# A change to a kernel

A Trainium2 kernel in Tile. Each change is traced through the code before it is run; then its result is given, and at the end why.

## The inputs

From the reference program:

~~~python
D_MODEL = 2048
BATCH = 1
SEQ = 512
DEPTH = 1
HEAD_DIM = 64
N_HEADS_SWA = 16
N_KV_SWA = 4
N_HEADS_SB = 16
WINDOW = 128
BLOCK = 128
MEM_LEN = 256
N_HEADS_MEM = 4
HEAD_DIM_MEM = D_MODEL // N_HEADS_MEM
D_SWA = N_HEADS_SWA * HEAD_DIM
D_KV_SWA = N_KV_SWA * HEAD_DIM
D_SB = N_HEADS_SB * HEAD_DIM
D_MIX = D_SWA + D_SB
D_IN = D_SWA + 2 * D_KV_SWA + 3 * D_SB
D_FF = -(-8 * D_MODEL // (3 * 256)) * 256
ALPHA = (2.0 * DEPTH) ** 0.25
BETA = (8.0 * DEPTH) ** -0.25
LN_EPS = 1e-5
RMS_EPS = 1e-6
kernel_name = "hymba_swa_sink_stickbreak_deepnorm_layer"
_first_inputs = setup_inputs
_narrow_inputs = setup_inputs
~~~

The reference program's inputs, by name, type and shape:

~~~text
x: float32 [1, 512, 2048]
mem: float32 [1, 256, 2048]
w_in: float32 [1, 2048, 4608]
sinks: float32 [1, 16]
g_swa: float32 [1, 1024]
g_sb: float32 [1, 1024]
w_o: float32 [1, 2048, 2048]
ln1_g: float32 [1, 2048]
ln1_b: float32 [1, 2048]
w_q_mem: float32 [1, 2048, 2048]
w_kv_mem: float32 [1, 2048, 4096]
w_o_mem: float32 [1, 2048, 2048]
ln2_g: float32 [1, 2048]
ln2_b: float32 [1, 2048]
w_gate_up: float32 [1, 2048, 11264]
w_down: float32 [1, 5632, 2048]
ln3_g: float32 [1, 2048]
ln3_b: float32 [1, 2048]
~~~

## The kernel

This version passes the check below. Parts that the changes do not touch are left out, as marked.

~~~python
from contextlib import ExitStack
import numpy as np
import concourse.bass as bass
import concourse.tile as tile
from concourse import mybir
from concourse._compat import with_exitstack
F32 = mybir.dt.float32
F32R = mybir.dt.float32r
AF = mybir.ActivationFunctionType
ALU = mybir.AluOpType
AX = mybir.AxisListType
P = 128
S = 512
D = 2048
NCH = D // P
NT = S // P
M = 256
FF = 5632
NFT = FF // P
ALPHA = 2.0 ** 0.25
# ... lines 21 to 33 stand in the diff
@with_exitstack
def layer(ctx, tc, io, out):
    nc = tc.nc
    ctx.enter_context(nc.allow_non_contiguous_dma(reason="layout"))
    ctx.enter_context(tc.manual_schedule(engines={mybir.EngineType.PE, mybir.EngineType.SP}))
    PS = bass.MemoryType.PSUM
# ... lines 40 to 50 stand in the diff
    def mtile(shape, name, dt=F32R):
        return pm.tile(shape, dt, tag="m", name=name)
    def ttile(role, shape, name, dt=F32):
# ... lines 54 to 61 stand in the diff
        return ps.tile([P, 2, 512], F32, tag="z", name=name, bufs=2)
    def ps_lin(name):
        return ps.tile([P, 512], F32, tag="lin", name=name, bufs=2)
    def ps_tr(name):
        return ps.tile([P, 512], F32, tag="tr", name=name)
    def ps_av(name):
        return ps.tile([P, 512], F32, tag="av", name=name)
    def four_banks(i, name):
        if i % 2 == 0:
            a, b = ps_z(f"{name}a"), ps_z(f"{name}b")
            return [a[:, 0], b[:, 0], a[:, 1], b[:, 1]]
        return [ps_lin(f"{name}a"), ps_lin(f"{name}b"), ps_tr(f"{name}c"), ps_av(f"{name}d")]
    def split(hi, lo, src):
        nc.scalar.copy(hi, src)
        return nc.vector.tensor_tensor(lo, src, f32(hi), op=ALU.subtract)
    def urgent(f, *args, **kw):
        with tc.high_priority():
            f(*args, **kw)
    def stage(src, name):
        st = pw.tile([P, 1024], F32, tag="ws", name=f"{name}s")
        nc.sync.dma_start(st, src)
        return st
    def unit(src, name):
        st = stage(src, name)
        hi = pw.tile([P, 1024], F32R, tag="wh", name=f"{name}h")
        lo = pw.tile([P, 1024], F32R, tag="wl", name=f"{name}l")
        latest[0] = split(hi, lo, st).ins
        return hi, lo
    latest = [None]
    def mm3(acc, lhs, rhs, first, last):
        lh, ll = lhs
        rh, rl = rhs
        nc.tensor.matmul(acc, lh, rh, start=first, stop=False)
        nc.tensor.matmul(acc, lh, rl, start=False, stop=False)
        nc.tensor.matmul(acc, ll, rh, start=False, stop=last)
# ... lines 97 to 101 left out
    def at(pair, *idx):
        return pair[0][idx], pair[1][idx]
    ALL = slice(None)
    def cs(i, w):
        return slice(i * w, (i + 1) * w)
    nc.scalar.preload_act_table_set("natural_log_exp_and_others")
    ident = const.tile([P, P], F32, name="ident")
# ... lines 109 to 130 left out
    for nb in range(2):
        acc = four_banks(nb, f"v{nb}")
        for u in range(8):
            if nb == 0 and u == 0:
                st, ws = pw.tile([P, 2, 512], F32, tag="ws", name="x0s"), pw.tile([P, 1024], F32, tag="ws", name="wvb0s")
                w = pw.tile([P, 1024], F32R, tag="wh", name="wvb0h"), pw.tile([P, 1024], F32R, tag="wl", name="wvb0l")
# ... lines 137 to 142 left out
            elif nb == 0:
                st = stage(io["xT"][u], f"x{u}").rearrange("p (c n) -> p c n", c=2)
# ... lines 145 to 155 left out
    acc = four_banks(0, "va")
# ... lines 157 to 165 left out
    def project(key, src, scale):
        name = key[0] + str(key[1])
        acc = ps_lin(f"pj{name}")
# ... lines 169 to 174 left out
        hl = gtile([P, 2, 512], name, F32R)
# ... lines 176 to 183 left out
    def load_mem():
        mh = [xtile(0, [P, 8, M], f"mh{i}") for i in range(2)]
        ml = [xtile(0, [P, 8, M], f"ml{i}") for i in range(2)]
        for u in range(4):
            st = stage(io["memT"][u], f"mem{u}").rearrange("p (c n) -> p c n", c=4)
# ... lines 189 to 203 left out
    def mem_values():
        load_mem()
        th = [xtile(1, [P, 8, M], f"mvh{i}") for i in range(2)]
# ... lines 207 to 210 left out
    class Head:
        def __init__(self, i):
            self.i = i
            self.o = None
# ... lines 215 to 242 left out
    class Stick:
        def __init__(self, p, n, head, avs):
            self.p, self.n, self.head, self.avs = p, n, head, avs
            self.needs = [("kb", p), ("qb", p)]
# ... lines 247 to 272 left out
        def parts(self):
            p, n = self.p, self.n
            def turn(kk):
                if kk == 0:
                    self.pth = ttile(2, [P, 1024], f"pbh{p}_{n}", F32R)
                    self.ptl = ttile(3, [P, 1024], f"pbl{p}_{n}", F32R)
                nn = min(2, n + 1 - kk)
                tr = ps_tr(f"trb{p}_{n}_{kk}")
                for i in range(nn):
                    for h in range(2):
                        nc.tensor.transpose(tr[:, cs(2 * i + h, P)], self.a[:, h, cs(kk + i, P)], ident)
                sl = slice(kk * 256, (kk + nn) * 256)
                urgent(split, self.pth[:, sl], self.ptl[:, sl], tr[:, :nn * 256])
# ... lines 286 to 297 left out
    class Window:
        def __init__(self, j, st, head):
            self.j, self.st, self.head = j, st, head
            self.needs = [("ka", j // 4), ("qa", j)]
        def scores(self):
            j, st = self.j, self.st
# ... lines 304 to 310 left out
            s4 = s.rearrange("p h (b n) -> p (h b) n", b=2)
# ... lines 312 to 333 left out
        def parts(self):
            j, st = self.j, self.st
# ... lines 336 to 338 left out
            def turn(b):
                s = self.s
                if b == 0:
                    self.pth = ttile(2, [P, 1024], f"pah{j}_{st}", F32R)
                    self.ptl = ttile(3, [P, 1024], f"pal{j}_{st}", F32R)
                tr = ps_tr(f"tra{j}_{st}_{b}")
                for i in range(len(kts(b))):
                    for h in range(2):
                        nc.tensor.transpose(tr[:, cs(2 * i + h, P)], s[:, h, b * 256 + i * P:b * 256 + (i + 1) * P], ident)
                w = len(kts(b)) * 256
                urgent(split, self.pth[:, b * 512:b * 512 + w], self.ptl[:, b * 512:b * 512 + w], tr[:, :w])
# ... lines 350 to 360 left out
    class Filler:
        def __init__(self):
            self.todo = []
            self.done = 0
        def add(self, gen):
            self.todo.append(gen)
        def run(self, n):
            while n > 0 and self.todo:
                try:
                    next(self.todo[0])
                    n -= 1
                    self.done += 1
                except StopIteration:
                    self.todo.pop(0)
# ... lines 375 to 377 left out
        def drain(self):
            while self.todo:
                self.run(1)
    fill = Filler()
    steps = []
# ... lines 383 to 394 left out
    for key in steps[0].needs:
# ... lines 396 to 398 left out
    for i in range(len(steps) + LAG + 2):
        pieces = steps[i - LAG].parts() if 0 <= i - LAG < len(steps) else []
# ... lines 401 to 406 left out
    for k in range(0, len(plan), 6):
        lo = max(k - 1, 0)
# ... lines 409 to 412 left out
        for i, pieces in enumerate(window, lo):
            for key in (steps[i].needs if i < len(steps) else []) + (steps[i + 1].needs if i + 1 < len(steps) else []):
                fill.until(key)
            for piece in pieces:
                piece()
                n += 1
                fill.run(base + quanta * n // count - fill.done)
    fill.drain()
    kth = [mtile([P, 4, M], f"kth{i}") for i in range(4)]
    ktl = [gtile([P, 4, M], f"ktl{i}", F32R) for i in range(4)]
    def kt(c):
        return kth[c // 4][:, c % 4], ktl[c // 4][:, c % 4]
    mixh = [mtile([P, 2, 512], f"mixh{i}") for i in range(8)]
    mixl = [mtile([P, 2, 512], f"mixl{i}") if i < 2 else ttile((0, 2, 3)[i % 3], [P, 2, 512], f"mixl{i}", F32R)
            for i in range(8)]
    def load_mix(u):
        st = stage(mix_d[u], f"mix{u}").rearrange("p (c n) -> p c n", c=2)
        split(mixh[u], mixl[u], st)
    for i, _ in enumerate(mem_project(io["w_mk"], "mk", kt)):
        if i % 16 == 15:
# ... lines 433 to 442 stand in the diff
                yield io["w_o"][nb, u], f"wo{nb}_{u}"
        for h in range(4):
            for nb in range(4):
                for u in range(2):
                    yield io["w_mo"][nb, h, u], f"wmo{nb}_{h}_{u}"
        for hp in range(2):
            for i2 in range(8):
                for h in (2 * hp, 2 * hp + 1):
                    yield io["w_mq"][h, i2], f"wmq{h}_{i2}"
        for half in range(2):
            for pair in range(2):
# ... lines 454 to 486 stand in the diff
    def ycol(t, nb):
        return y[t][nb // 2][:, cs(nb % 2, 512)]
    def residual(t, nb, acc):
        urgent(nc.vector.scalar_tensor_tensor, ycol(t, nb), ycol(t, nb), ALPHA, acc, op0=ALU.mult, op1=ALU.add)
    stats = {}
    def bn(name, t, nb):
        if (name, t) not in stats:
            stats[name, t] = sm.tile([P, 4, 6], F32, tag="bst", name=f"{name}st{t}", bufs=4)
        nc.vector.bn_stats(stats[name, t][:, nb], ycol(t, nb))
    for nb in range(4):
        acc = four_banks(nb, f"wo{nb}")
        for u in range(8):
            w = next_unit()
            for c in range(2):
                for t in range(NT):
                    k = 2 * u + c
                    lhs = (mixh[u][:, c, cs(t, P)], mixl[u][:, c, cs(t, P)])
                    mm3(acc[t], lhs, at(w, ALL, cs(c, 512)), k == 0, k == 15)
            if nb == 0:
                nc.sync.dma_start(y[u % 4][u // 4], io["x_nat"][u % 4, u // 4])
        for t in range(NT):
            residual(t, nb, acc[t])
            bn("n1", t, nb)
    def load_gb(gname, bname, tile_of=gtile):
        g = [tile_of([P, 1024], f"{gname}{i}", F32) for i in range(2)]
        b = [tile_of([P, 1024], f"{bname}{i}", F32) for i in range(2)]
        for i in range(2):
            nc.sync.dma_start(g[i], io[gname][cs(i, 1024)].partition_broadcast(P))
            nc.sync.dma_start(b[i], io[bname][cs(i, 1024)].partition_broadcast(P))
        return g, b
    def measure(name, ts, nbs):
        for t in ts:
            for nb in nbs:
# ... lines 520 to 526 stand in the diff
        mv = sm.tile([P, 4], F32, tag="mv", name=f"{name}mv{t}", bufs=4)
        nc.vector.bn_aggr(mv[:, 0:2], stats[name, t])
        mu, v, r0, r1 = (mv[:, i:i + 1] for i in range(4))
        nc.vector.tensor_scalar_add(v, v, LN_EPS)
        nc.scalar.activation(r0, v, AF.Ln)
        nc.scalar.activation(r0, r0, AF.Exp, scale=-0.5)
        nc.vector.scalar_tensor_tensor(r1, r0, v, r0, op0=ALU.mult, op1=ALU.mult)
        nc.vector.tensor_scalar(r1, r1, -0.5, 1.5, op0=ALU.mult, op1=ALU.add)
        nc.vector.tensor_tensor(r0, r0, r1, op=ALU.mult)
        return mu, r0
    def normalise(t, mu, r0, gb, shared, to):
        g, b = gb
        if shared:
# ... lines 540 to 546 stand in the diff
                nc.gpsimd.tensor_tensor(yn, yn, gc, op=ALU.mult)
                nc.scalar.mul(yn, yn, r0)
                nc.gpsimd.tensor_tensor(yn, yn, bc, op=ALU.add)
                continue
            nc.vector.scalar_tensor_tensor(yn, yc, mu, gc, op0=ALU.subtract, op1=ALU.mult)
            yield
            nc.vector.scalar_tensor_tensor(yn, yn, r0, bc, op0=ALU.mult, op1=ALU.add)
            yield
    def transposed(name):
        hh, hl = {}, {}
        def put(t, nb, bank):
            if nb not in hh:
                hh[nb] = xtile(nb // 2, [P, 4, 512], f"{name}h{nb}")
                hl[nb] = xtile(nb // 2, [P, 4, 512], f"{name}l{nb}")
            tr = bank(f"{name}tr{t}_{nb}")
            for c in range(4):
                o = (nb % 2) * 512 + c * P
                nc.tensor.transpose(tr[:, cs(c, P)], y[t][nb // 2][:, o:o + P], ident)
            urgent(split, hh[nb][:, :, cs(t, P)], hl[nb][:, :, cs(t, P)], tr.rearrange("p (c n) -> p c n", c=4))
            yield
# ... lines 567 to 570 left out
    def free_bank(name):
        spare.append(spare.pop(0))
        return spare[-1](name)
    class Side(Filler):
        def run(self, n):
            if self.todo:
                with tc.issue_after(latest[0]):
                    super().run(n)
    side = Side()
    gb = load_gb("ln1_g", "ln1_b", mtile)
    put, hc = transposed("h1")
    for t in range(NT):
        to = [mtile([P, 1024], f"y{t}_{i}", F32) if t == 1 else ttile(t, [P, 1024], f"y{t}_{i}") for i in range(2)]
        side.add(layer_norm(t, "n1", gb, to=to))
    for nb in range(2):
# ... lines 586 to 588 left out
        for nb in range(4):
# ... lines 590 to 600 left out
    side.drain()
    for nb in range(2, 4):
# ... lines 603 to 605 left out
    def keys(hp, i2):
        name = f"kq{hp}_{i2}"
        banks = (ps_lin, ps_lin), (ps_tr, ps_av)
        acc = [bank(f"{name}_{i}") for i, bank in enumerate(banks[i2 % 2])]
        spare[:] = banks[1 - i2 % 2]
        kh, kl = mtile([P, 2, 512], f"{name}h"), mtile([P, 2, 512], f"{name}l")
# ... lines 612 to 622 left out
    def soft(hp, t, sc):
        sc = sc.rearrange("p (h m) -> p h m", h=2)
        pr = otile(f"pr{hp}_{t}").rearrange("p (h m) -> p h m", h=2)
        nm = sm.tile([P, 2], F32, tag="nm", name=f"mnm{hp}_{t}")
        rs = sm.tile([P, 2], F32, tag="rs", name=f"mrs{hp}_{t}")
        nc.vector.tensor_reduce(nm, sc, axis=AX.X, op=ALU.max)
# ... lines 629 to 633 left out
        nc.vector.tensor_tensor(pr, pr, rs.unsqueeze(2).to_broadcast([P, 2, M]), op=ALU.mult)
        def turn(tr):
            for i in range(2):
                for m in range(2):
                    nc.tensor.transpose(tr[:, cs(2 * i + m, P)], pr[:, i, cs(m, P)], ident)
            for i in range(2):
                h = 2 * hp + i
                if h not in pth:
                    pth[h], ptl[h] = mtile([P, 2, 512], f"pmh{h}"), mtile([P, 2, 512], f"pml{h}")
                urgent(split, pth[h][:, :, cs(t, P)], ptl[h][:, :, cs(t, P)],
                       tr[:, cs(i, 256)].rearrange("p (m n) -> p m n", m=2))
# ... lines 645 to 652 left out
    for hp in range(2):
        acc = four_banks(0, f"s{hp}")
        for i2 in range(8):
            following = keys(*divmod(8 * hp + i2 + 1, 8)) if (hp, i2) != (1, 7) else None
            if i2 < 7:
                scores(acc, i2, kq, range(NT))
            kq = following if i2 < 7 else kq
            if hp == 1 and i2 in (2, 3, 4, 5):
                turns.pop(0)((ps_lin if i2 % 2 else ps_tr)(f"ptr0_{i2}"))
        last, kq = kq, following
        done = {}
        for ts in ((0, 2), (1, 3)):
            scores(acc, 7, last, ts[:1])
            scores(acc, 7, last, ts[1:])
            done.update((t, soft(hp, t, acc[t])) for t in ts)
        turns += [done[t] for t in range(NT)]
# ... lines 669 to 675 stand in the diff
            spare[:] = [ps_tr, ps_av, ps_lin, ps_lin] if pair == 1 else [ps_z1]
            for h in range(4):
                for j in range(2):
                    nb = 2 * pair + j
                    w = next_unit()
                    if turns and 2 * h + j >= TURN:
                        turns.pop(0)(ps_z1(f"ptr1_{h}_{j}"))
                    for c in range(2):
                        for i in range(2):
                            mm3(acc[2 * i + j], pmem(h, c, 2 * half + i), at(w, ALL, cs(c, 512)),
                                h == 0 and c == 0, h == 3 and c == 1)
                    side.run(SIDE2)
            for i in range(2):
                for j in range(2):
                    t, nb = 2 * half + i, 2 * pair + j
                    residual(t, nb, acc[2 * i + j])
            side.add(measure("n2", (2 * half, 2 * half + 1), (2 * pair, 2 * pair + 1)))
# ... lines 693 to 792 stand in the diff
def _tiles_ws(w):
    k, n = w.shape
    return np.ascontiguousarray(w.reshape(k // 1024, 8, P, n // P, P).transpose(3, 0, 2, 1, 4)).reshape(
        n // P, k // 1024, P, 1024)
def _tiles_as(w):
    k, n = w.shape
    return np.ascontiguousarray(w.reshape(k // 256, 2, P, n // 512, 512).transpose(3, 0, 2, 1, 4)).reshape(
        n // 512, k // 256, P, 1024)
def _arrange(inp):
    a = {k: np.asarray(v) for k, v in inp.items()}
    x, mem = a["x"][0], a["mem"][0]
    w_in = a["w_in"][0]
    order = [a_head(j, half) for j in range(8) for half in range(2)]
    rows = np.concatenate([np.arange(h * 64, h * 64 + 64) for h in order])
    r = {}
# ... lines 808 to 810 left out
    r["w_qa"] = _tiles_ws(w_in[:, :1024][:, rows])
    r["w_ka"] = _tiles_ws(w_in[:, 1024:1280])
    r["w_va"] = np.ascontiguousarray(w_in[:, 1280:1536].reshape(4, 4, P, 256).transpose(0, 2, 1, 3)).reshape(4, P, 1024)
    r["w_qb"] = _tiles_ws(w_in[:, 1536:2560])
    r["w_kb"] = _tiles_ws(w_in[:, 2560:3584])
    r["w_vb"] = _tiles_as(w_in[:, 3584:4608])
    w_o = a["w_o"][0]
    r["w_o"] = _tiles_as(np.concatenate([w_o[:1024][rows], w_o[1024:]], axis=0))
    r["g_mix"] = np.ascontiguousarray(
        np.concatenate([a["g_swa"][0][rows], a["g_sb"][0]]).reshape(16, P).T)
    r["sinks"] = np.ascontiguousarray(a["sinks"][0][order])
    w_kv = a["w_kv_mem"][0]
    r["w_mk"] = _tiles_ws(w_kv[:, :D])
    r["w_mv"] = _tiles_ws(w_kv[:, D:])
    wq = a["w_q_mem"][0].T
# ... lines 826 to 833 stand in the diff
    bd = np.zeros((P, P), np.float32)
    bd[:64, :64] = bd[64:, 64:] = 1.0 / 64
    r["bd"] = bd
    q = np.arange(P)[:, None]
    kk = np.arange(256)[None]
    far = np.float32(1e30)
    d0, d1 = q - kk, q + P - kk
    dm0 = np.where(d0 >= 0, d0, far).astype(np.float32)
    dm1 = np.where((d1 >= 0) & (d1 < P), d1, far).astype(np.float32)
    r["dmt"] = np.ascontiguousarray(np.stack([dm0, dm1], axis=1))
    return r
def kernel(**inputs):
    import concourse.bacc as bacc
    from concourse.bass_utils import run_bass_kernel_spmd
    arrays = _arrange(inputs)
    nc = bacc.Bacc("TRN2", target_bir_lowering=False, num_devices=1)
    io = {k: nc.dram_tensor(f"in_{k}", v.shape, mybir.dt.from_np(v.dtype), kind="ExternalInput").ap()
# ... lines 851 to 856 left out
~~~

## The check

Each version is built for the chip and then run in the instruction-level simulator with its race detector on. The run must end, and the outputs must be finite and agree with the reference within bounds. A version can fail by a data race, a semaphore race, a deadlock, NaN or inf, wrong values, a read of memory that it has not written, or a refusal by the build. The simulator fills memory that was never written with NaN and refuses most reads of bytes that still belong to an earlier tile. Tile gives a tile its slot at its first write; tiles of one tag take their slots in the order in which the code first writes them, while other ready work may be reordered; a deadlock over slots is found when the kernel is built. The race detector takes semaphore waits and drains, with what follows from them, as order. Queue order serves between TensorE's matmuls and transposes, except in the row-tile case below; on another engine it does not order a compute instruction's write after an earlier compute instruction's read, whatever the distance. It also counts as data races, when nothing orders them, two engines on one PSUM bank and 32-partition quadrant, reads included; two matmuls from different row tiles of one tiling mode into one bank and quadrant; and two Pool instructions in which different Q7 cores both read or both write the same 16 partitions, the cores being counted from each operand's start partition. A wait on an engine's compute instruction covers its earlier compute instructions. Most reads of SBUF or PSUM bytes last written under another tensor's name are refused, padding included.

## Change 1, to the kernel above

~~~diff
--- before.py
+++ after.py
@@ -21,13 +21,15 @@
 LN_EPS = 1e-5
 RMS_EPS = 1e-6
 MEM_SCALE = 512.0 ** -0.5
-FF_CHUNKS = [6, 6, 5, 3, 2]
+NB = FF // 512
+DOWN = [8, 8, 6]
+EARLY = 3
+LOADS = 2
 LAG = 2
 SIDE = 2
 SIDE2 = 2
 SIDE3 = 2
 AHEAD = 2
-HALVED = 2
 TURN = 2
 def a_head(j, half):
     return 4 * (2 * (j // 4) + half) + j % 4
@@ -40,11 +42,15 @@
     const = ctx.enter_context(tc.tile_pool(name="const", bufs=1))
     px = ctx.enter_context(tc.tile_pool(name="px", bufs=4))
     pm = ctx.enter_context(tc.tile_pool(name="pm", bufs=14))
+    sm = ctx.enter_context(tc.tile_pool(name="sm", bufs=2))
     pt = ctx.enter_context(tc.tile_pool(name="pt", bufs=2))
     pg = ctx.enter_context(tc.tile_pool(name="pg", bufs=4))
     pw = ctx.enter_context(tc.tile_pool(name="pw", bufs=3))
-    sm = ctx.enter_context(tc.tile_pool(name="sm", bufs=2))
-    ps = ctx.enter_context(tc.tile_pool(name="ps", bufs=1, space=PS))
+    banks = ctx.enter_context(ExitStack())
+    def open_banks(k):
+        banks.close()
+        return banks.enter_context(tc.tile_pool(name=f"ps{k}", bufs=1, space=PS, reuse_waits="tile"))
+    ps = open_banks(0)
     dram = ctx.enter_context(tc.tile_pool(name="dram", bufs=1, space=bass.MemoryType.DRAM))
     def xtile(half, shape, name, dt=F32R):
         return px.tile(shape, dt, tag=f"x{half}", name=name)
@@ -54,8 +60,8 @@
         return pt.tile(shape, dt, tag=f"t{role}", name=name)
     def gtile(shape, name, dt=F32):
         return pg.tile(shape, dt, tag="g", name=name)
-    def otile(name):
-        return sm.tile([P, 512], F32, tag="o", name=name, bufs=4)
+    def otile(name, dt=F32):
+        return sm.tile([P, 512], dt, tag="o", name=name, bufs=4)
     def f32(ap):
         return ap.bitcast(F32)
     def ps_z(name):
@@ -433,10 +439,6 @@
             load_mix(i // 16)
     vt = mem["v"]
     vo_d = dram.tile([4, 4, P, 1024], F32, name="vo_d")
-    chunks, at0 = [], 0
-    for n in FF_CHUNKS:
-        chunks.append(list(range(at0, at0 + n)))
-        at0 += n
     def coming():
         for nb in range(4):
             for u in range(8):
@@ -454,33 +456,100 @@
                 for h in range(4):
                     for nb in (2 * pair, 2 * pair + 1):
                         yield vo_d[nb, h], f"wvo{half}_{nb}_{h}"
-        def glu_units(prs, name):
-            for pr in prs:
-                for f in (2 * pr, 2 * pr + 1):
-                    for gu in range(2):
-                        for u in range(2):
-                            yield io["w_gu"][f, gu, u], f"wgu{name}{f}_{gu}_{u}"
-        def down_units(prs):
-            for nb in range(4):
-                for pr in prs:
-                    yield io["w_dn"][pr, nb], f"wdn{pr}_{nb}"
-        for half in range(2):
-            yield from glu_units(chunks[0][:HALVED], f"{half}_")
-        skip = HALVED
-        for ch in chunks[:-2]:
-            yield from glu_units(ch[skip:], "")
-            yield from down_units(ch)
-            skip = 0
-        yield from glu_units(chunks[-2] + chunks[-1], "")
-        yield from down_units(chunks[-2])
-    source = coming()
+        for n in range(EARLY):
+            for b in (0, 2):
+                for g in range(4):
+                    yield io["w_gu"][n, b, g], f"wge{n}_{b}_{g}"
+    def steps(name, src, groups, partial):
+        a, b = {}, {}
+        def load(tiles, make, blk, g):
+            def f():
+                tiles[g] = make(g)
+                nc.sync.dma_start(tiles[g], src(blk, g))
+            return f
+        def a_tile(g):
+            return gtile([P, 1024], f"{name}a{g}")
+        def b_tile(g):
+            return ttile(2 + g % 2, [P, 1024], f"{name}b{g}")
+        def st_tile(g):
+            return pw.tile([P, 1024], F32, tag="ws", name=f"{name}s{g}")
+        def hilo(src_):
+            hi = pw.tile([P, 1024], F32R, tag="wh", name=f"{name}h")
+            lo = pw.tile([P, 1024], F32R, tag="wl", name=f"{name}l")
+            split(hi, lo, src_)
+            return hi, lo
+        def add(dst, x):
+            nc.vector.tensor_tensor(dst, dst, x, op=ALU.add)
+        def summed(dst, x, g):
+            def f():
+                add(dst[g], x[g])
+                return hilo(dst[g])
+            return f
+        def plain(x, g, then=None):
+            def f():
+                w = hilo(x[g])
+                if then:
+                    add(then[g], x[g])
+                return w
+            return f
+        every = range(groups)
+        for g in every:
+            yield load(a, a_tile, 0, g), (lambda: None) if partial else plain(a, g)
+        for g in every:
+            st = {}
+            yield load(st, st_tile, 1, g), summed(a, st, g)
+        for g in every:
+            yield load(b, b_tile, 3, g), summed(a, b, g)
+        for g in every:
+            yield None, plain(b, g)
+        for g in every:
+            st = {}
+            yield load(st, st_tile, 1, g), summed(b, st, g)
+        if not partial:
+            for g in every:
+                st = {}
+                yield load(st, st_tile, 2, g), plain(st, g, then=a)
+            for g in every:
+                yield None, plain(a, g)
+        else:
+            for g in every:
+                st = {}
+                yield load(st, st_tile, 2, g), summed(a, st, g)
+    def weights():
+        queue = []
+        def make():
+            w = queue.pop(0)()
+            return [w] if w else []
+        for name, src, groups, partial in block_products:
+            for load, f in steps(name, src, groups, partial):
+                if load:
+                    load()
+                queue.append(f)
+                if len(queue) > LOADS:
+                    yield from make()
+        while queue:
+            yield from make()
+    def gate_up(n):
+        return lambda b, g: io["w_gu"][n, b, g]
+    def down(n, g0):
+        return lambda b, g: io["w_dn"][n, b, g0 + g]
+    full = list(range(EARLY, NB))
+    gu_order = [n for pair in zip(full, range(EARLY)) for n in pair] + full[EARLY:]
+    starts = [sum(DOWN[:i]) for i in range(len(DOWN))]
+    block_products = [(f"gu{n}", gate_up(n), 4, n < EARLY) for n in gu_order] + [
+        (f"dn{i}_{n}", down(n, starts[i] // 2), DOWN[i] // 2, False) for i in range(len(DOWN)) for n in range(2)]
+    def all_weights():
+        for n in coming():
+            yield unit(*n)
+        yield from weights()
+    source = all_weights()
     ahead = []
     def next_unit():
         while len(ahead) <= AHEAD:
-            n = next(source, None)
-            if n is None:
+            w = next(source, None)
+            if w is None:
                 break
-            ahead.append(unit(*n))
+            ahead.append(w)
         return ahead.pop(0)
     x0 = [xtile(0, [P, 2, 1024], f"x0_{t}", F32) for t in range(NT)]
     y = [[x0[t][:, i] for i in range(2)] for t in range(NT)]
@@ -520,7 +589,7 @@
                 bn(name, t, nb)
             yield
     def layer_norm(t, name, gb, shared=(), to=None):
-        yield from normalise(t, *moments(t, name), gb, shared, to or y[t])
+        yield from normalise(t, *moments(t, name), gb, shared, to)
         if to:
             y[t] = to
     def moments(t, name):
@@ -540,7 +609,8 @@
             neg = sm.tile([P, 4], F32, tag="nm", name=f"neg{t}")[:, :1]
             nc.gpsimd.tensor_scalar_mul(neg, mu, -1.0)
         for nb in range(4):
-            yc, yn = ycol(t, nb), to[nb // 2][:, cs(nb % 2, 512)]
+            yc = ycol(t, nb)
+            yn = to[nb // 2][:, cs(nb % 2, 512)] if to else yc
             gc, bc = g[nb // 2][:, cs(nb % 2, 512)], b[nb // 2][:, cs(nb % 2, 512)]
             if nb in shared:
                 nc.scalar.activation(yn, yc, AF.Identity, bias=neg)
@@ -669,7 +739,69 @@
     def pmem(h, c, t):
         return pth[h][:, c, cs(t, P)], ptl[h][:, c, cs(t, P)]
     gb2 = load_gb("ln2_g", "ln2_b")
-    put, hc = transposed("h2")
+    y_d = dram.tile([2, 2, P, 4, 512], F32, name="y_d")
+    early_d = dram.tile([EARLY, 2, P, 2, 512], F32, name="early_d")
+    f_d = dram.tile([len(DOWN), 7, 2, P, 2048], F32, name="f_d")
+    raw = {}
+    blocks = {}
+    def put(t, nb, bank):
+        key = (t // 2, nb // 2)
+        if key not in raw:
+            raw[key] = xtile(1, [P, 8, 256], f"hr{key[0]}{key[1]}", F32)
+        tr = bank(f"h2tr{t}_{nb}")
+        for c in range(4):
+            o = (nb % 2) * 512 + c * P
+            nc.tensor.transpose(tr[:, cs(c, P)], y[t][nb // 2][:, o:o + P], ident)
+        c0 = (nb % 2) * 4
+        urgent(nc.scalar.copy, raw[key][:, c0:c0 + 4, cs(t % 2, P)], tr.rearrange("p (c n) -> p c n", c=4))
+        yield
+    def block(name, tile_of):
+        hi, lo = tile_of(name + "h"), tile_of(name + "l")
+        blocks[name] = hi, lo
+        return hi, lo
+    def x_halves(half):
+        def of(name):
+            w = xtile(half, [P, 8, 256], name)
+            return [w[:, 0:4], w[:, 4:8]]
+        return of
+    def m_halves(name):
+        return [mtile([P, 4, 256], f"{name}{j}") for j in range(2)]
+    def split_block(name, src, hi, lo):
+        for j in range(2):
+            split(hi[j], lo[j], src[:, cs(j, 4)])
+            yield
+    def first_half(kh):
+        name = ("a11", "a12")[kh]
+        hi, lo = block(name, x_halves(0))
+        yield from split_block(name, raw[0, kh], hi, lo)
+    def combine(dst, f):
+        for j in range(2):
+            f(*(r[:, cs(j, 4)] for r in dst))
+            yield
+    def minus(out_, x, z):
+        nc.vector.scalar_tensor_tensor(out_, x, -1.0, z, op0=ALU.mult, op1=ALU.subtract)
+    def less(out_, x, z):
+        nc.vector.tensor_tensor(out_, x, z, op=ALU.subtract)
+    def second_half():
+        r11, r12, r21, r22 = (raw[k] for k in ((0, 0), (0, 1), (1, 0), (1, 1)))
+        yield from split_block("a22", r22, *block("a22", m_halves))
+        yield from combine((r22, r22, r21), less)
+        yield from split_block("s1", r22, *block("s1", m_halves))
+        yield from combine((r21, r11, r21), less)
+        yield from combine((r11, r22, r11), minus)
+        blocks["s2"] = m_halves("s2h"), x_halves(1)("s2l")
+        yield from split_block("s2", r11, *blocks["s2"])
+        yield from combine((r12, r12, r11), minus)
+        yield from split_block("s3", r21, *block("s3", m_halves))
+        yield from split_block("s4", r12, *block("s4", x_halves(1)))
+    def a_block(name, c):
+        hi, lo = blocks[name]
+        return hi[c // 4][:, c % 4], lo[c // 4][:, c % 4]
+    def keep(t):
+        for i in range(2):
+            nc.gpsimd.dma_start(y_d[:, i].rearrange("n p t c -> p n t c")[:, :, t],
+                                y[t][i].rearrange("p (n c) -> p n c", n=2))
+        yield
     for half in range(2):
         for pair in range(2):
             acc = four_banks(1 - pair, f"pvo{half}_{pair}")
@@ -693,100 +825,286 @@
         for i in range(2):
             side.add(layer_norm(2 * half + i, "n2", gb2))
         if half == 0:
+            for nb in range(4):
+                for i in range(2):
+                    side.add(put(i, nb, free_bank))
+                if nb % 2 == 1:
+                    side.add(first_half(nb // 2))
             for i in range(2):
-                for nb in range(4):
-                    side.add(put(i, nb, free_bank))
+                side.add(keep(i))
     spare[:] = [ps_tr, ps_av, ps_z1, ps_z1]
+    for nb in range(4):
+        for i in range(2):
+            side.add(put(2 + i, nb, free_bank))
     for i in range(2):
-        for nb in range(4):
-            side.add(put(2 + i, nb, free_bank))
-    def glu(fh, fl, ga, ua, name):
-        sg = otile(name)[:, :ga.shape[-1]]
-        nc.scalar.activation(sg, ga, AF.Silu)
-        nc.vector.tensor_tensor(sg, sg, ua, op=ALU.mult)
-        split(fh, fl, sg)
-    def gate_up(a, cols):
-        for u in range(2):
-            w = next_unit()
-            for c in range(8):
-                mm3(a, at(w, ALL, cs(c, P)), at(hc(8 * u + c), ALL, cols), u == 0 and c == 0, u == 1 and c == 7)
-            side.run(SIDE3)
-    def ftiles(pr):
-        return mtile([P, 2, 512], f"fh{pr}"), mtile([P, 2, 512], f"fl{pr}")
-    def swiglu(pr):
-        fh, fl = ftiles(pr)
-        for i in range(2):
-            acc = []
-            for gu in range(2):
-                acc.append(ps_lin(f"gu{2 * pr + i}_{gu}"))
-                gate_up(acc[gu], ALL)
-            glu(fh[:, i], fl[:, i], acc[0], acc[1], f"sg{pr}_{i}")
-        return fh, fl
-    def swiglu_halves(prs):
-        fs = [ftiles(pr) for pr in prs]
-        for half in range(2):
-            cols = cs(half, 256)
-            for pr, (fh, fl) in zip(prs, fs):
-                for i in range(2):
-                    f = 2 * pr + i
-                    acc = []
-                    for gu in range(2):
-                        acc.append(ps_lin(f"gh{f}_{gu}_{half}")[:, :256])
-                        gate_up(acc[gu], cols)
-                    glu(fh[:, i, cols], fl[:, i, cols], acc[0], acc[1], f"sg{pr}_{i}_{half}")
-            side.drain()
-        return fs
-    started = [False]
-    def down(prs, fs, blocks):
-        for nb in blocks:
-            acc = four_banks(nb, f"dn{prs[0]}_{nb}")
-            for i, pr in enumerate(prs):
-                w = next_unit()
-                for c in range(2):
-                    for t in range(NT):
-                        mm3(acc[t], at(fs[i], ALL, c, cs(t, P)), at(w, ALL, cs(c, 512)),
-                            i == 0 and c == 0, i == len(prs) - 1 and c == 1)
-                side.run(1)
-            for t in range(NT):
-                if started[0]:
-                    urgent(nc.vector.tensor_tensor, ycol(t, nb), ycol(t, nb), acc[t], op=ALU.add)
+        side.add(keep(2 + i))
+    side.add(second_half())
+    def product(acc, name, g, w, first, last, ts=(0, 1)):
+        for c in range(2):
+            ah, al = a_block(name, 2 * g + c)
+            wh, wl = at(w, ALL, cs(c, 512))
+            for t in ts:
+                for i, (l, r) in enumerate(((ah, wh), (ah, wl), (al, wh))):
+                    nc.tensor.matmul(acc[:, t], l[:, cs(t, P)], r, start=first and c == 0 and i == 0,
+                                     stop=last and c == 1 and i == 2, skip_group_check=True)
+    for n in range(EARLY):
+        es = [otile(f"ee{n}_{t}") for t in range(2)]
+        for j, name in enumerate(("a11", "a12")):
+            acc = ps_z(f"ge{n}_{j}")
+            for g in range(4):
+                product(acc, name, g, next_unit(), g == 0, g == 3)
+                side.run(SIDE3)
+            for t in range(2):
+                if j == 0:
+                    e = es[t]
+                    urgent(nc.scalar.copy, e, acc[:, t])
                 else:
-                    residual(t, nb, acc[t])
-        started[0] = True
-    fs = swiglu_halves(chunks[0][:HALVED])
-    gb = load_gb("ln3_g", "ln3_b")
-    for ch in chunks[:-2]:
-        fs += [swiglu(pr) for pr in ch[len(fs):]]
-        down(ch, fs, range(4))
-        fs = []
-    f1 = [swiglu(pr) for pr in chunks[-2]]
-    f2 = [swiglu(pr) for pr in chunks[-1]]
-    tc.keep_in_program_order(nc.scalar.preload_act_table_set("natural_log_exp_and_others"))
-    res = {}
-    def resident():
-        for pr in chunks[-1]:
-            for half in range(2):
-                wh, wl = xtile(half, [P, 2, 1024], f"rh{pr}_{half}"), xtile(half, [P, 2, 1024], f"rl{pr}_{half}")
-                for i in range(2):
-                    nb = 2 * half + i
-                    split(wh[:, i], wl[:, i], stage(io["w_dn"][pr, nb], f"wdn{pr}_{nb}"))
-                    res[pr, nb] = (wh[:, i], wl[:, i])
-                    yield
-    down(chunks[-2], f1, [0])
-    side.add(resident())
-    down(chunks[-2], f1, [1, 2, 3])
+                    e = otile(f"ec{n}_{t}")
+                    urgent(nc.vector.tensor_tensor, e, es[t], acc[:, t], op=ALU.add)
+                nc.gpsimd.dma_start(early_d[n, j][:, t], e)
     side.drain()
-    for t in range(NT):
-        acc = four_banks(t, f"dl{t}")
-        n = len(chunks[-1])
-        for nb in range(4):
-            for i, pr in enumerate(chunks[-1]):
-                for c in range(2):
-                    mm3(acc[nb], at(f2[i], ALL, c, cs(t, P)), at(res[pr, nb], ALL, cs(c, 512)),
-                        i == 0 and c == 0, i == n - 1 and c == 1)
-            urgent(nc.vector.tensor_tensor, ycol(t, nb), ycol(t, nb), acc[nb], op=ALU.add)
-            urgent(bn, "n3", t, nb)
-        for _ in layer_norm(t, "n3", gb, {2: (2, 3), 3: (3,)}.get(t, ())):
+    ps = open_banks(1)
+    PRODUCTS = [("a11", 0), ("s1", 1), ("s2", 0), ("s4", 1), ("s3", 0), ("a12", 2), ("a22", 0)]
+    F_BLOCKS = {"a11": 0, "a12": 1, "a22": 2, "s1": 3, "s2": 4, "s3": 5, "s4": 6}
+    tt, stt = nc.vector.tensor_tensor, nc.vector.scalar_tensor_tensor
+    hooks = {}
+    def at_step(block_, place, f):
+        block_, place = block_ + int(place // 7), place % 7
+        hooks.setdefault((block_, int(place), int(place % 1 * block_products[block_][2])), []).append(f)
+    def quad(name):
+        return ttile(0, [P, 2, 512], name)
+    class GateUp:
+        def __init__(self, i, n):
+            self.i, self.n, self.partial = i, n, n < EARLY
+        def begin(self):
+            if self.partial:
+                self.e1 = quad(f"e1_{self.n}")
+                nc.sync.dma_start(self.e1, early_d[self.n, 0])
+                def load():
+                    self.cl = [otile(f"cl{self.n}_{t}") for t in range(2)]
+                    for t in range(2):
+                        nc.gpsimd.dma_start(self.cl[t], early_d[self.n, 1][:, t])
+                at_step(self.i, 2.75, load)
+        def end(self, place, acc):
+            n = self.n
+            if place == 0:
+                self.e1 = quad(f"e1_{n}")
+                urgent(nc.scalar.copy, self.e1, acc)
+            elif place == 1:
+                self.e5 = quad(f"e5_{n}")
+                urgent(nc.scalar.copy, self.e5, acc)
+            elif place == 2:
+                self.f = xtile(1, [P, 4, 512], f"f{n}", F32)
+                self.u2, self.u3 = self.f[:, 0:2], self.f[:, 2:4]
+                self.chained(self.u2, acc)
+            elif place == 3:
+                urgent(tt, self.u2, self.u2, acc, op=ALU.add)
+                if self.partial:
+                    for t in range(2):
+                        nc.scalar.activation(self.cl[t], self.cl[t], AF.Silu)
+                        stt(self.u2[:, t], self.u2[:, t], -1.0, self.cl[t], op0=ALU.mult, op1=ALU.mult)
+            elif place == 4:
+                self.chained(self.u3, acc)
+                tt(self.u3, self.u3, self.e5, op=ALU.add)
+            elif place == 5:
+                urgent(tt, self.e1, self.e1, acc, op=ALU.add)
+                nc.scalar.activation(self.e1, self.e1, AF.Silu)
+                stt(self.u2, self.u2, -1.0, self.e1, op0=ALU.mult, op1=ALU.mult)
+            elif place == 6:
+                if self.partial:
+                    urgent(tt, self.e1, self.e1, acc, op=ALU.add)
+                    acc = self.e1
+                urgent(nc.scalar.activation, self.e5, acc, AF.Silu)
+                urgent(stt, self.u3, self.u3, -1.0, self.e5, op0=ALU.mult, op1=ALU.mult)
+                for j, place in ((0, 0.5), (1, 1.25)):
+                    at_step(self.i + 1, place + (block_kinds[self.i + 1].partial and place == 0.5),
+                            lambda j=j: self.turn(j))
+        def chained(self, dst, acc):
+            if self.partial:
+                urgent(tt, dst, self.e1, acc, op=ALU.add)
+            else:
+                urgent(nc.scalar.copy, dst, acc)
+        def turn(self, j):
+            pr = 2 * self.n + j
+            bank = [ps.tile([P, 512], F32, tag=f"tr{k}", name=f"ftr{k}_{pr}") for k in range(2)]
+            for k in range(2):
+                for t in range(NT):
+                    o = (2 * j + k) * P
+                    nc.tensor.transpose(bank[k][:, cs(t, P)], self.f[:, t, o:o + P], ident)
+            x1 = otile(f"fx{pr}")
+            urgent(nc.scalar.copy, x1, bank[0])
+            a11, a21 = (x1[:, cs(h, 256)] for h in range(2))
+            a12, a22 = (bank[1][:, cs(h, 256)] for h in range(2))
+            chunk, slot = divmod(pr, 8)
+            def pieces(tile_):
+                return tile_.rearrange("p (b n) -> p b n", b=2)
+            def keep_blocks(b, hi, lo):
+                for k, v in enumerate((hi, lo)):
+                    nc.gpsimd.dma_start(f_d[chunk, b:b + 2, k].rearrange("b p n -> p b n")[:, :, cs(slot, 256)],
+                                        f32(pieces(v)))
+            s12, s34 = otile(f"fs12_{pr}"), otile(f"fs34_{pr}")
+            less(s12[:, 0:256], a22, a21)
+            minus(s12[:, 256:512], s12[:, 0:256], a11)
+            less(s34[:, 0:256], a11, a21)
+            minus(s34[:, 256:512], a12, s12[:, 256:512])
+            first = otile(f"fa{pr}", F32R)
+            split(first[:, 0:256], first[:, 256:512], a11)
+            nc.gpsimd.dma_start(f_d[chunk, 0].rearrange("k p n -> p k n")[:, :, cs(slot, 256)], f32(pieces(first)))
+            for b, src_ in ((1, bank[1]), (3, s12), (5, s34)):
+                hi, lo = otile(f"fh{b}_{pr}", F32R), otile(f"fl{b}_{pr}", F32R)
+                split(hi, lo, src_)
+                keep_blocks(b, hi, lo)
+    class Down:
+        partial = False
+        def __init__(self, i, chunk, n):
+            self.i, self.chunk, self.n = i, chunk, n
+            self.last = chunk == len(DOWN) - 1
+        def begin(self):
+            self.y11, self.y21 = load_q(self, 0, 0, quad), load_q(self, 0, 1, quad)
+            def rest():
+                u = xtile(1, [P, 4, 512], f"yu{self.i}", F32)
+                nc.gpsimd.dma_start(u, y_d[self.n, 1])
+                self.y12, self.y22 = u[:, 0:2], u[:, 2:4]
+            if self.chunk == 0 and self.n == 0:
+                at_step(self.i, 1.5, rest)
+            else:
+                rest()
+        def update(self, y_, acc, first, op):
+            if first and self.chunk == 0:
+                urgent(stt, y_, y_, ALPHA, acc, op0=ALU.mult, op1=op)
+            else:
+                urgent(tt, y_, y_, acc, op=op)
+        def end(self, place, acc):
+            if place == 0:
+                self.update(self.y11, acc, True, ALU.add)
+            elif place == 1:
+                self.update(self.y22, acc, True, ALU.subtract)
+            elif place == 2:
+                self.update(self.y12, acc, True, ALU.subtract)
+            elif place == 3:
+                self.update(self.y12, acc, False, ALU.subtract)
+                self.done(self.y12, 1, 0)
+            elif place == 4:
+                self.update(self.y22, acc, False, ALU.subtract)
+                self.done(self.y22, 1, 1)
+            elif place == 5:
+                self.update(self.y11, acc, False, ALU.add)
+                self.done(self.y11, 0, 0)
+            elif place == 6:
+                self.update(self.y21, acc, True, ALU.add)
+                self.done(self.y21, 0, 1)
+        def done(self, y_, nh, th):
+            if not self.last:
+                nc.gpsimd.dma_start(y_d[self.n, nh][:, cs(th, 2)], y_)
+                return
+            for t in range(2):
+                final[2 * th + t, 2 * nh + self.n] = y_[:, t]
+                urgent(bn, "n3", 2 * th + t, 2 * nh + self.n)
+    final = {}
+    def load_q(self, nh, th, tile_of):
+        q = tile_of(f"yq{self.i}_{nh}{th}")
+        nc.gpsimd.dma_start(q, y_d[self.n, nh][:, cs(th, 2)])
+        return q
+    class Last(Down):
+        def begin(self):
+            pass
+        def fetch(self):
+            def m(name):
+                return mtile([P, 2, 512], name, F32)
+            def t3(name):
+                return ttile(3, [P, 2, 512], name)
+            self.y11, self.y21 = load_q(self, 0, 0, m), load_q(self, 0, 1, m)
+            self.y12, self.y22 = load_q(self, 1, 0, m), load_q(self, 1, 1, t3)
+    def ycol(t, nb):
+        return final[t, nb]
+    block_kinds = [GateUp(i, n) for i, n in enumerate(gu_order)]
+    for i in range(len(DOWN)):
+        for n in range(2):
+            kind = Last if (i, n) == (len(DOWN) - 1, 1) else Down
+            block_kinds.append(kind(len(block_kinds), i, n))
+    last = block_kinds[-1]
+    def f_blocks(chunk, before):
+        size = DOWN[chunk] * 256
+        def get(tiles, name, k):
+            at0 = 0
+            for ft, o, w in tiles:
+                nc.sync.dma_start(f32(ft)[:, o:o + w], f_d[chunk, F_BLOCKS[name], k][:, at0:at0 + w])
+                at0 += w
+        def fetch(name, k, state):
+            hl = "hl"[k]
+            if name in ("a11", "a12", "s4") or (name, k) == ("s2", 1):
+                tiles = [(xtile(0 if name[0] == "a" else 1, [P, 2048], f"{name}{hl}{chunk}"), 0, size)]
+            elif size == 2048:
+                tiles = [(mtile([P, 1024], f"{name}{hl}{chunk}_{j}"), 0, 1024) for j in range(2)]
+            else:
+                if "rest" not in state:
+                    state["rest"] = mtile([P, 1024], f"{name}r{chunk}")
+                tiles = [(mtile([P, 1024], f"{name}{hl}{chunk}"), 0, 1024), (state["rest"], 512 * k, size - 1024)]
+            get(tiles, name, k)
+            state[k] = tiles
+        def rows(state, k, c):
+            o = c * 256
+            for ft, o0, w in state[k]:
+                if o < w:
+                    return ft[:, o0 + o:o0 + o + 256]
+                o -= w
+        for j, (name, _) in enumerate(PRODUCTS):
+            state = {}
+            for k in range(2):
+                at_step(before, 2 + 1.5 * j + 0.75 * k, lambda name=name, k=k, state=state: fetch(name, k, state))
+            down_blocks[chunk, name] = lambda c, state=state: (rows(state, 0, c), rows(state, 1, c))
+    down_blocks = {}
+    hold = {}
+    def a_block(name, c):
+        if hold["chunk"] is None:
+            hi, lo = blocks[name]
+            return hi[c // 4][:, c % 4], lo[c // 4][:, c % 4]
+        return down_blocks[hold["chunk"], name](c)
+    for i, kind in enumerate(block_kinds):
+        hold["chunk"] = getattr(kind, "chunk", None)
+        chunk = 0 if hold["chunk"] is None else hold["chunk"] + 1
+        following = block_kinds[i + 1] if i + 1 < len(block_kinds) else None
+        if following and getattr(following, "chunk", None) != hold["chunk"]:
+            f_blocks(chunk, i)
+        groups = block_products[i][2]
+        if kind is last:
+            def load_last_gb():
+                hold["gb"] = load_gb("ln3_g", "ln3_b", mtile)
+            at_step(i, 3.4, load_last_gb)
+        elif following is last:
+            at_step(i, 4.4, last.fetch)
+        kind.begin()
+        acc, begun = {}, set()
+        for place, (name, role) in enumerate(PRODUCTS):
+            if kind.partial and place in (0, 5):
+                continue
+            if role not in acc:
+                acc[role] = ps.tile([P, 2, 512], F32, tag=f"z{(i + role) % 3}", name=f"zz{i}_{role}")
+            z = acc[role]
+            fresh = role not in begun
+            begun.add(role)
+            if kind is last and place == 6:
+                ws = [next_unit() for _ in range(groups)]
+                for t in range(2):
+                    for g in range(groups):
+                        product(z, name, g, ws[g], False, g == groups - 1, (t,))
+            else:
+                for g in range(groups):
+                    for f in hooks.pop((i, place, g), ()):
+                        f()
+                    product(z, name, g, next_unit(), fresh and g == 0, g == groups - 1)
+            kind.end(place, z)
+            if kind is last and place == 4:
+                tc.keep_in_program_order(nc.scalar.preload_act_table_set("natural_log_exp_and_others"))
+            if kind is last and place == 5:
+                for t in range(2):
+                    for _ in layer_norm(t, "n3", hold["gb"]):
+                        pass
+                    for nb in range(4):
+                        nc.sync.dma_start(out[cs(t, P), cs(nb, 512)], ycol(t, nb))
+    assert not hooks
+    for t in range(2, NT):
+        for _ in layer_norm(t, "n3", hold["gb"], {2: (2, 3), 3: (3,)}[t]):
             pass
         for nb in range(4):
             nc.sync.dma_start(out[cs(t, P), cs(nb, 512)], ycol(t, nb))
@@ -826,8 +1144,10 @@
     r["w_mq"] = np.ascontiguousarray(wq.reshape(4, 4, P, 8, 256).transpose(0, 3, 2, 1, 4)).reshape(4, 8, P, 1024)
     r["w_mo"] = np.ascontiguousarray(_tiles_as(a["w_o_mem"][0])).reshape(4, 4, 2, P, 1024)
     w_gu = a["w_gate_up"][0]
-    r["w_gu"] = np.ascontiguousarray(np.stack([_tiles_ws(w_gu[:, :FF]), _tiles_ws(w_gu[:, FF:])], axis=1))
-    r["w_dn"] = np.ascontiguousarray(_tiles_as(a["w_down"][0]).transpose(1, 0, 2, 3))
+    r["w_gu"] = np.ascontiguousarray(w_gu.reshape(2, 4, 2, P, 2, NB, 512).transpose(5, 0, 4, 1, 3, 2, 6)).reshape(
+        NB, 4, 4, P, 1024)
+    r["w_dn"] = np.ascontiguousarray(a["w_down"][0].reshape(NFT // 4, 2, 2, P, 2, 2, 512).transpose(
+        5, 2, 4, 0, 3, 1, 6)).reshape(2, 4, NFT // 4, P, 1024)
     for n in ("ln1_g", "ln1_b", "ln2_g", "ln2_b", "ln3_g", "ln3_b"):
         r[n] = np.ascontiguousarray(a[n][0])
     r["ident"] = np.eye(P, dtype=np.float32)
~~~

### Trace

1. The diff by hunk:
 - Constants: `NB`=11, `DOWN`=[8,8,6], `EARLY`=3, `LOADS`=2; `HALVED` goes.
 - Pools: `sm` moves earlier; PSUM sits in an ExitStack and can be reopened; `otile` takes a dtype.
 - `coming`/`weights`: gate/up and down weights arrive as four blocks, are summed on VectorE, then split (tags g, t2, t3, ws, wh, wl).
 - `layer_norm`/`normalise`: `to` may be None, so in place.
 - After the memory heads: `y_d`, `early_d`, `f_d` in DRAM, `raw` in x1, operand blocks in x0, x1, m.
 - MLP: early products, new PSUM tags z0..z2, tr0, tr1, then `GateUp`, `Down`, `Last`, with hooks.
 - Host: `w_gu` and `w_dn` relaid.

2. Is the seven-product algebra right? The weights in order are `plain(a)`=B11, then B11+B12, B11+B12+B22, `plain(b)`=B22, B22+B12, B21, and the sum of all four. The left sides are a11, s1=A22-A21, s2=-s1-A11 (`minus` gives -x-z), s4=-A12-s2, s3=A11-A21, a12, a22. Role 0 accumulates a11, s2, s3, a22; role 1 s1, s4; role 2 a12.
 Place 2 plus place 3: A11B11+s2(B11+B12+B22)+s1(B11+B12)+s4B22. Since s1+s2=-A11 and s2+s4=-A12, this is -A11B12-A12B22, which is -C12. `Down` subtracts both; `GateUp` multiplies by -1.0.
 Places 1 and 4 give -A21B12-A22B22=-C22. Place 6 gives B11 coefficient A21, B21 coefficient A22, and zero for B12 and B22: C21. Place 0 plus 5 is C11. All four hold.

3. Partial blocks skip places 0 and 5. `steps` with `partial` returns nothing for block 0 and folds block 2 in by `summed(a, st, g)`, so five products get five sets of weights. `early_d[n,0]` holds A11B11 and `early_d[n,1]` adds A12B21; weights `(0, 2)` are B11 and B21. Places 2, 4 and 6 each add e1. Role 0 then starts fresh at place 2 through `role not in begun`. Consistent.

4. Do the host layouts match? `w_gu` axes become n, kh, gu, g, p, c, 512: block 2kh+gu, row 1024kh+256g+128c+p. `raw[(t//2, nb//2)]` has chunk (nb%2)*4+c, so a_block index 2g+c fits.
 `w_dn` rows split as 512g+256a+128b+p with K half b. In `turn`, f tile is 4n+2j+k, bank k is the half, and pr=2n+j gives slot 2g+a. `starts[i] // 2` is 0, 4, 8; groups 4, 4, 3. `y_d[n,i]` holds column i*1024+n*512, and `final[.., 2*nh+n]` agrees.

5. PSUM. The new pool has three two-bank tags and two one-bank tags: eight banks. Block i role 1 takes z(i+1)%3 and ends at place 3; block i+1 role 0 takes the same tag later. Role 2 of i ends at place 5, before role 1 of i+1; role 0 of i ends at place 6, before role 2 of i+1. Each `acc[:, t]` is one bank, started once. VectorE or ScalarE reads a partial sum, then later matmuls without start add: the Trainium skill's PSUM page says that hardware allows a synchronised read inside a group, every matmul in `product` has `skip_group_check=True`, and Tile supplies the waits. The bits stay set between.

6. Slots of x1. Four raws fill it. s2l is first written after r22's last read (`combine((r11, r22, r11), minus)`), so it takes r22's slot. s4h and s4l follow the last reads of r11 and, after the s3 split, r21. `f` then takes r12's. `f` of the next block is written at place 2; both turns run at 0.5 or 1.5, and 1.25, before that.
 In block 11 `rest` is hooked at (11,1,2), after turn 1 at (11,1,1), and y22 is first needed at the end of place 1. It closes.

7. Slots of m, fourteen. Gate/up: a22 4, s1 4, s2h 2, s3 4: fourteen. A full chunk has the same count. Fetches come at 2+1.5j+0.75k: s1 at 3.5 after its old use at place 1; a22 at place 4 of the next block after old place 6, and before its own place 6.
 Chunk 2 has 3+2+3+3=11. `last.fetch` takes three at (15,4,1), between the two a22 fetches: fourteen. `load_last_gb` needs four at (16,3,1); s1's three and s2's two are past. x0 stays at a11 and a12, four.

8. Tag o, four slots, ten tiles per turn. x1, s12, s34, first fill it. fh1 and fl1 need two slots while s12 and s34 are unread. x1 is free after the `first` split, and `first` after its DMA, so those two serve; slots come from a free pool, not by rotation. Then fh1 and fl1 free by their DMAs for fh3 and fl3. A rotating allocator would lock here, but x1 in step 6 likewise frees out of order and the described allocator permits it. The `cl` pair at place 2.75 comes after the turns and leaves at place 3. No cycle.

9. Weight pipeline. With `LOADS`=2 the third load precedes the first use: three ws tiles, three slots. wh/wl: two ahead plus the current. In `Last` place 6, three units are taken at once, and they are the last three. Next block's a0 load comes once the old a0's split has been emitted, so four g slots suffice. gb2's readers run early in 24 early units at `SIDE3`=2, before the first `a_tile`, and do not depend on later SP loads.
 t3 in block 15 holds b1 and `Last`'s y22; block 16's b1 takes the former after release.

10. Order of DRAM traffic. Chunk 0 is fetched in block 10 and holds n 0 to 3, computed in blocks 0 to 5. Chunk 2's last turns run in block 11, fetch begins in block 14. All 1536 read columns were written (slots 0 to 5). The DRAM arrays are Tile tiles, so the edges are tracked.

11. Operand legality. `less(s12, a22, a21)` and `minus(s34, a12, s12)` each have one PSUM input. gpsimd touches only SBUF and DRAM. `f32(...)` on both ends keeps DMA dtypes equal, so no cast on SP; the bits in `f_d` were already rounded by F32R writes. Rebound names (`ycol`, `a_block`, `put`, `steps`, `ps`) are used in the new sense only after `side.drain()`.
 `assert not hooks`: each key's g is below its group count, and no key falls in a skipped place or in `Last` place 6.

12. Final norm. At `Last` place 5, t 0 and 1 have all four columns (y12 at 3, y11 at 5, n=0 before). t 2 and 3 wait for place 6. bst holds four tiles.

13. What remains uncertain is builder behaviour: `reuse_waits="tile"`, repeated tile names such as `{name}h`, and F32R tiles filled by DMA through an F32 view. No printed line shows a failure. The riskiest access is fl1's slot in `turn`, closed by the DMA of `first` emitted just before it. The forecast is a pass.

Verdict before the run: it passes the check (chance of passing: 77 in 100).

### Result

The version passed the check. It also gave the right result on a Trainium2 chip.

## Why change 1 passed

A near version deadlocked:

~~~text
DeadlockException: Deadlock detected!
Tile fs34_7_12580 (needed by I-12583, InstTensorTensor from kernel.py::784) is waiting for a slot of tag 'o' of pool 'sm' (bufs=4); all of that tag's slots are held by cl0_0_12543, cl0_1_12544, fs12_7_12579, fx7_12577.
Tile ftr1_6_12627 (needed by I-12632, InstMatmult from kernel.py::931) is waiting for a slot of tag 'tr1' of pool 'ps1' (bufs=1); all of that tag's slots are held by ftr1_7_12568.
Tile gu0h_12688 (needed by I-12690, InstTensorCopy from kernel.py::81) is waiting for a slot of tag 'wh' of pool 'pw' (bufs=3); all of that tag's slots are held by gu0h_12551, gu0h_12610, gu0h_12669.
[cut]
~~~

From that version to this one:

~~~diff
--- before.py
+++ after.py
@@ -881,7 +881,9 @@
                 self.e1 = quad(f"e1_{self.n}")
                 nc.sync.dma_start(self.e1, early_d[self.n, 0])
-                self.cl = [otile(f"cl{self.n}_{t}") for t in range(2)]
-                for t in range(2):
-                    nc.sync.dma_start(self.cl[t], early_d[self.n, 1][:, t])
+                def load():
+                    self.cl = [otile(f"cl{self.n}_{t}") for t in range(2)]
+                    for t in range(2):
+                        nc.gpsimd.dma_start(self.cl[t], early_d[self.n, 1][:, t])
+                at_step(self.i, 2.75, load)
         def end(self, place, acc):
             n = self.n
~~~

The place where the near version locked is tag `o`, four slots. Within `turn`, `s34` is first written while `x1` and `s12` still have readers to come: `less(s34[:, 0:256], a11, a21)`, the split of `a11`, and `split(hi, lo, src_)`. So three slots must be free at that point.

The near version made the two `cl` tiles and loaded them in `begin`. Their only reader is the Silu/product code at `place == 3`. Block 0 is n=3 and block 1 is n=0, partial, so block 0's turns run inside block 1: j=1 at 1.25, then j=0 at 1.5. With `cl0_0` and `cl0_1` held, only two slots remain. The message lists these two plus `fs12_7` and `fx7` as holders and `fs34_7` as waiting. `ftr1_6` and `gu0h` wait behind it.

`at_step(self.i, 2.75, load)` puts the pair's first write after both turns and before place 3, so the turns have all four slots. The rule, that a tile takes its slot at its first write and that a cycle over slots stops the build, is from the check's text; the message shows it. The hunk also moves the load from sync to gpsimd; either edit alone is not run.

The trace in hindsight. Step 8 decided it: "The cl pair at place 2.75 comes after the turns and leaves at place 3", the very line that the near version lacks. Its ten tiles per turn recount correctly.

Step 11 is false if it means the drain just before `ps = open_banks(1)`: "used in the new sense only after `side.drain()`". The new `put` is queued in the half loop, and `next_unit`'s lookahead enters `weights()`, hence `steps`, during the early products. This is harmless. Step 10's "Chunk 0 is fetched in block 10" is half true: by 2+1.5j+0.75k seven of the fourteen fetches fall in block 11, which is later still and does no harm.

Step 8 leaned on a free-pool allocator and step 13 left `reuse_waits="tile"`, repeated names and F32R tiles filled through an F32 view open. The pass settles that the build accepts these here, and the chip run gave the right result.

To carry over. When a change lets a helper's tiles share a tag with a pair held across steps, count at each first write the slots still awaiting a later reader, including hooked work from the previous block.
